# A change to a kernel

A Trainium2 kernel in Tile for eight cores. Each change is traced through the code before it is run; then its result is given, and at the end why.

## The inputs

From the reference program:

~~~python
D_MODEL = 1024
BATCH = 1
SEQ = 512
DEPTH = 2
DEC_BATCH = 1
DEC_SEQ = 1024
PAST_LEN = 128
HEAD_DIM = 64
GRID_W = 64
A_HEADS = 8
A_KV_HEADS = 2
A_ROPE_THETA = 10000.0
A_Q_BLOCK = 128
B_HEADS = 8
B_PATTERNS = ((128, 1), (512, 4), (2048, 16))
B_ROPE_THETA = 500000.0
B_ROPE_DIMS = HEAD_DIM // 4
B_Q_BLOCK = 64
C_HEADS = 12
C_WIN_H = 8
C_WIN_W = 16
D_GROUPS = 4
D_GROUP_DIM = 64
A_WIDTH = A_HEADS * HEAD_DIM
A_KV_WIDTH = A_KV_HEADS * HEAD_DIM
B_WIDTH = B_HEADS * HEAD_DIM
C_WIDTH = C_HEADS * HEAD_DIM
D_WIDTH = D_GROUPS * D_GROUP_DIM
AB_SPLITS = (A_WIDTH, A_KV_WIDTH, A_KV_WIDTH, A_WIDTH, B_WIDTH, B_WIDTH, B_WIDTH, B_WIDTH)
AB_IN = sum(AB_SPLITS)
AB_OUT = A_WIDTH + B_WIDTH
CD_SPLITS = (C_WIDTH, C_WIDTH, C_WIDTH, C_WIDTH, D_WIDTH, D_WIDTH)
CD_IN = sum(CD_SPLITS)
CD_OUT = C_WIDTH + D_WIDTH
N_EVEN = (DEPTH + 1) // 2
N_ODD = DEPTH // 2
EPS = 1e-6
NEG_INF = -1e30
kernel_name = 'hybrid_bidir_encoder_two_groups'
_drawn_inputs = setup_float32
def setup_float32(seed: int = 0) -> dict:
    key = jax.random.key(0)
    ks = jax.random.split(key, 16)
    f32 = jnp.float32
    d = D_MODEL
    return {
        'x_prompt': jax.random.normal(ks[0], (BATCH, SEQ, d), f32),
        'x_sample': jax.random.normal(ks[1], (DEC_BATCH, DEC_SEQ, d), f32),
        'c_prompt': jax.random.normal(ks[2], (BATCH, d), f32),
        'c_sample': jax.random.normal(ks[3], (DEC_BATCH, d), f32),
        'pre_g': 1.0 + 0.1 * jax.random.normal(ks[4], (DEPTH, d), f32),
        'post_g': 1.0 + 0.1 * jax.random.normal(ks[5], (DEPTH, d), f32),
        'ada_w': 0.3 * d ** -0.5 * jax.random.normal(ks[6], (DEPTH, d, 3 * d), f32),
        'ada_b': 0.01 * jax.random.normal(ks[7], (DEPTH, 3 * d), f32),
        'w_in_ab': d ** -0.5 * jax.random.normal(ks[8], (N_EVEN, d, AB_IN), f32),
        'w_out_ab': AB_OUT ** -0.5 * jax.random.normal(ks[9], (N_EVEN, AB_OUT, d), f32),
        'qn_a': 1.0 + 0.1 * jax.random.normal(ks[10], (N_EVEN, HEAD_DIM), f32),
        'kn_a': 1.0 + 0.1 * jax.random.normal(ks[11], (N_EVEN, HEAD_DIM), f32),
        'w_in_cd': d ** -0.5 * jax.random.normal(ks[12], (N_ODD, d, CD_IN), f32),
        'w_out_cd': CD_OUT ** -0.5 * jax.random.normal(ks[13], (N_ODD, CD_OUT, d), f32),
        'rpb_c': 0.1 * jax.random.normal(ks[14], (N_ODD, C_HEADS, 2 * C_WIN_H - 1, 2 * C_WIN_W - 1), f32),
        'lin_d': D_WIDTH ** -0.5 * jax.random.normal(ks[15], (N_ODD, D_WIDTH, D_WIDTH), f32),
    }
def setup_float32(seed=0):
    import zlib
    import numpy as np
    out = dict(_drawn_inputs(seed))
    spreads = {}
    factors = {'ada_b': 3.288, 'qn_a': 8.0, 'kn_a': 8.0, 'rpb_c': 8.0}
    for name, (base, spread) in spreads.items():
        noise = np.random.default_rng([zlib.crc32(name.encode()), seed]).standard_normal(out[name].shape)
        drawn = base * np.exp(spread * noise) if base else spread * noise
        out[name] = __import__('jax').numpy.asarray(drawn.astype(out[name].dtype))
    for name, factor in factors.items():
        out[name] = (out[name] * factor).astype(out[name].dtype)
    return out
def setup_inputs():
    return {k: jnp.asarray(v).astype(jnp.bfloat16) for k, v in setup_float32(0).items()}
~~~

## The kernel

This version passes the check below.

~~~python
import math
import numpy as np
import ml_dtypes
from concourse import mybir
import concourse.bass as bass
BF = mybir.dt.bfloat16
F32 = mybir.dt.float32
AF = mybir.ActivationFunctionType
AX = mybir.AxisListType
OP = mybir.AluOpType
NEG = -1e30
EPS = 1e-6
G8 = [list(range(8))]
def input_shard_spec():
    return {
        "ada_w": (None, None, ("core_a", "core_b", "hbm")),
        "ada_b": (None, ("core_a", "core_b", "hbm")),
    }
def _bf(a):
    return np.ascontiguousarray(np.asarray(a, np.float64)).astype(np.float32).astype(ml_dtypes.bfloat16)
def _ln2_pair():
    best = None
    for ka in range(128):
        a = 1.0 + ka / 128.0
        b = float(_bf([math.log(2.0) / a])[0])
        e = abs(a * b - math.log(2.0))
        if best is None or e < best[0]:
            best = (e, a, b)
    return best[1], best[2]
def _consts():
    I = np.eye(128)
    J = I[::-1]
    la, lb = _ln2_pair()
    c = {}
    c["I"] = I
    c["NI"] = -I
    c["J"] = J
    c["IA"] = la * I
    c["ONE"] = np.ones((128, 128))
    o64 = np.zeros((128, 128))
    o64[:64, :64] = 1.0 / 64
    o64[64:, 64:] = 1.0 / 64
    c["O64"] = o64
    RA = np.zeros((64, 64))
    for d in range(64):
        base = d - d % 32
        RA[base + (d % 32 + 16) % 32, d] = 1
    RB = np.zeros((64, 64))
    for d in range(16):
        RB[(d + 8) % 16, d] = 1
    Z = np.zeros((64, 64))
    c["R1"] = np.block([[RA, Z], [Z, RB]])
    c["R2"] = np.block([[RB, Z], [Z, RA]])
    k = np.arange(64)
    C64 = np.cos(2 * np.pi * np.outer(k, k) / 64) / 8
    S64 = np.sin(2 * np.pi * np.outer(k, k) / 64) / 8
    c["C64"] = np.block([[C64, Z], [Z, C64]])
    c["S64"] = np.block([[S64, Z], [Z, S64]])
    p = np.arange(128)[:, None]
    f = np.arange(384)[None, :] - 64
    c["BM"] = np.where((f >= p) & (f <= p + 128), 0.0, NEG)
    def m23(R, ch):
        tq = 512 * ch + 4 * np.arange(128)
        tk = 4 * np.arange(16 * R)
        d = np.abs(tq[:, None] - tk[None, :])
        cnt = (d <= 256).astype(int) + (d % 16 == 0)
        return np.choose(cnt, [NEG, 0.0, lb])
    c["M23S"] = np.concatenate([m23(16, 0), m23(16, 1)], 1)
    c["M23P"] = m23(8, 0)
    pos = np.arange(1024)
    row, col = pos // 64, pos % 64
    inva = 10000.0 ** (-np.arange(0, 32, 2) / 32)
    invb = 500000.0 ** (-np.arange(0, 16, 2) / 16)
    cA = np.zeros((64, 1024)); sA = np.zeros((64, 1024))
    cB = np.ones((64, 1024)); sB = np.zeros((64, 1024))
    for d in range(64):
        ang = (row if d < 32 else col) * inva[d % 16]
        cA[d] = np.cos(ang)
        sA[d] = np.sin(ang) * (-1 if d % 32 < 16 else 1)
    for d in range(16):
        ang = pos * invb[d % 8]
        cB[d] = np.cos(ang)
        sB[d] = np.sin(ang) * (-1 if d < 8 else 1)
    c["COS1"] = np.concatenate([cA, cB]); c["SIN1"] = np.concatenate([sA, sB])
    c["COS2"] = np.concatenate([cB, cA]); c["SIN2"] = np.concatenate([sB, sA])
    def order(R):
        if R == 16:
            return [(i // 8, i % 8) for i in range(128)]
        return [((i % 64) // 8, 8 * (i // 64) + i % 8) for i in range(128)]
    def cmask(R):
        cb = 128 // R
        od = order(R)
        krev = np.array([od[127 - i][0] for i in range(128)])
        kcev = np.array([od[127 - i][1] for i in range(128)])
        out = []
        def blk(qb, kb, edge):
            ccols = []
            for qr, qc in od:
                r0 = min(max(qr - 4, 0), R - 8)
                rv = (krev >= r0) & (krev < r0 + 8)
                Q = qb * cb + qc
                K = kb * cb + kcev
                c0 = min(max(Q - 8, 0), 48) if edge else Q - 8
                cv = (K >= c0) & (K < c0 + 16)
                ccols.append(np.where(rv & cv, 0.0, NEG))
            return np.stack(ccols, 1)
        for dlt in (-1, 0, 1):
            out.append(blk(100 + dlt, 100, False))
        nb = 64 // cb
        for qb, kb in ((0, 0), (0, 1), (nb - 1, nb - 2), (nb - 1, nb - 1)):
            out.append(blk(qb, kb, True))
        return np.concatenate(out, 1)
    c["CMS"] = cmask(16)
    c["CMP"] = cmask(8)
    return c
_C = _consts()
_SMALL = ["I", "NI", "J", "IA", "ONE", "O64", "R1", "R2", "C64", "S64", "BM", "M23S", "M23P"]
_ROPE = ["COS1", "SIN1", "COS2", "SIN2"]
_CM = ["CMS", "CMP"]
def _dft():
    tS = np.array([w * 64 + r * 8 + c for r in range(8) for w in range(16) for c in range(8)])
    tP = np.array([w * 64 + r * 8 + c for r in range(8) for w in range(8) for c in range(8)])
    aS = 2 * np.pi * ((tS[:, None] * tS[None, :]) % 1024) / 1024
    aP = 2 * np.pi * ((tP[:, None] * tP[None, :]) % 512) / 512
    S = np.stack([np.cos(aS), -np.sin(aS)]) / 32.0
    P = np.stack([np.cos(aP), -np.sin(aP)]) / math.sqrt(512.0)
    return _bf(S), _bf(P)
def kernel(tc, ins, outs):
    nc = tc.nc
    V, A_, P_, T_, S_ = nc.vector, nc.scalar, nc.gpsimd, nc.tensor, nc.sync
    pid = nc.partition_id()
    from contextlib import ExitStack
    es = ExitStack()
    sb = es.enter_context(tc.tile_pool(name="sb", bufs=1))
    wk = es.enter_context(tc.tile_pool(name="wk", bufs=2))
    pp = es.enter_context(tc.tile_pool(name="pp", bufs=2, space=bass.MemoryType.PSUM))
    def ps_s():
        return pp.tile([128, 1024], F32, tag="s", name="ps_s")
    def ps_o():
        return pp.tile([128, 512], F32, tag="o", name="ps_o")
    def ps_p(dt=F32, n=512):
        return pp.tile([128, n], dt, tag="p", name="ps_p")
    def mm(out, l, r, st=True, sp=True, skip=False):
        T_.matmul(out, lhsT=l, rhs=r, start=st, stop=sp, skip_group_check=skip)
    XP = sb.tile([64, 1024], BF, tag="XP", name="XP")
    S_.dma_start(out=XP[:], in_=ins["x_prompt"][0].rearrange("(r c) d -> r c d", c=64)[:, bass.ds(pid * 8, 8), :])
    XS = sb.tile([128, 1024], BF, tag="XS", name="XS")
    S_.dma_start(out=XS[:], in_=ins["x_sample"][0].rearrange("(r c) d -> r c d", c=64)[:, bass.ds(pid * 8, 8), :])
    widths = {k: _C[k].shape[1] for k in _SMALL}
    tot = sum(widths.values())
    cst_d = nc.inline_tensor(_bf(np.concatenate([_C[k] for k in _SMALL], 1)), name="cst_small")
    cst = sb.tile([128, tot], BF, name="cst")
    A_.dma_start(out=cst[:], in_=cst_d[:, :])
    K = {}
    o = 0
    for k in _SMALL:
        K[k] = cst[:, o:o + widths[k]]
        o += widths[k]
    vr = sb.tile([54, 128], BF, name="vr")
    A_.dma_start(out=vr[0:8, :], in_=ins["c_prompt"][0].rearrange("(k p) -> k p", p=128))
    A_.dma_start(out=vr[8:16, :], in_=ins["c_sample"][0].rearrange("(k p) -> k p", p=128))
    A_.dma_start(out=vr[16:32, :], in_=ins["pre_g"].rearrange("l (k p) -> (l k) p", p=128))
    A_.dma_start(out=vr[32:48, :], in_=ins["post_g"].rearrange("l (k p) -> (l k) p", p=128))
    A_.dma_start(out=vr[48:54, :], in_=ins["ada_b"].rearrange("l (k p) -> (l k) p", p=128))
    adwt = sb.tile([128, 2, 8, 384], BF, tag="DS", name="adwt")
    adw = [adwt[:, 0], adwt[:, 1]]
    A_.dma_start(out=adw[0], in_=ins["ada_w"][0].rearrange("(k p) c -> p k c", p=128))
    gq = sb.tile([128, 1], F32, name="gq")
    gk = sb.tile([128, 1], F32, name="gk")
    gqb = sb.tile([128, 1], BF, name="gqb")
    gkb = sb.tile([128, 1], BF, name="gkb")
    V.memset(gqb[:], 1.0)
    V.memset(gkb[:], 1.0)
    S_.dma_start(out=gqb[0:64, :], in_=ins["qn_a"][0].rearrange("(p o) -> p o", o=1))
    S_.dma_start(out=gkb[64:128, :], in_=ins["kn_a"][0].rearrange("(p o) -> p o", o=1))
    V.tensor_scalar(gq[:], gqb[:], 0.125, None, op0=OP.mult)
    V.tensor_copy(gk[:], gkb[:])
    epst = sb.tile([128, 1], F32, name="epst")
    V.memset(epst[:], EPS)
    W0 = sb.tile([128, 8, 512], BF, tag="W", name="W0")
    wab = ins["w_in_ab"][0].rearrange("(k p) c -> p k c", p=128)
    kv = pid // 4
    offs = [(0, pid), (1280, pid), (1792, pid), (512, kv), (768, pid), (2816, pid), (640, kv), (2304, pid)]
    for i, (o, m) in enumerate(offs):
        S_.dma_start(out=W0[:, :, i * 64:i * 64 + 64], in_=wab[:, :, bass.ds(m * 64 + o, 64)])
    rope_d = nc.inline_tensor(_bf(np.concatenate([_C[k] for k in _ROPE], 1)), name="cst_rope")
    rope = sb.tile([128, 4, 1024], BF, tag="rope", name="rope")
    S_.dma_start(out=rope[:], in_=rope_d[:, :].rearrange("p (a b) -> p a b", a=4))
    xT = sb.tile([128, 3, 8, 64], BF, tag="xT", name="xT")
    pt = ps_p(BF, 1024)
    for k in range(8):
        T_.transpose(pt[:, k * 64:(k + 1) * 64], XP[:, k * 128:(k + 1) * 128], K["I"][0:64, 0:64])
    V.tensor_copy(xT[:, 0], pt[:, 0:512].rearrange("p (k t) -> p k t", k=8))
    pt2 = ps_p(BF, 1024)
    for k in range(8):
        T_.transpose(pt2[:, k * 128:(k + 1) * 128], XS[:, k * 128:(k + 1) * 128], K["I"])
    for h in range(2):
        V.tensor_copy(xT[:, 1 + h], pt2[:].rearrange("p (k h t) -> p h k t", k=8, h=2)[:, h])
    def rinv_of(src, nm):
        sq = wk.tile([128, 8, 64], BF, tag="sq", name="sq")
        A_.activation(sq[:], src, AF.Square)
        ps = ps_p()
        for k in range(8):
            mm(ps[:, 0:64], K["ONE"], sq[:, k, :], k == 0, k == 7)
        r = wk.tile([128, 64], F32, tag="rinv", name="rinv")
        A_.activation(r[:], ps[:, 0:64], AF.Ln, bias=epst[:], scale=1.0 / 1024)
        A_.activation(r[:], r[:], AF.Exp, scale=-0.5)
        return r
    def bc_tok(r):
        return r[:].unsqueeze(1).broadcast_to([128, 8, 64])
    ev = sb.tile([128, 3, 8, 512], BF, tag="ev", name="ev")
    def gather(c, src):
        with tc.collective(replica_groups=G8, shared_outs=[ev[:, c]], sems=1) as cc:
            inc = cc.remote_dma_broadcast_einops(ev[:, c], src[:].rearrange("p k t -> p (k t)"), remote_sem=cc.sems[0],
                                                 repeat="R p f -> S p R f")
            cc.wait_inc(cc.sems[0], inc, acquire=[ev[:, c]])
    for c in range(3):
        r = rinv_of(xT[:, c], f"x{c}")
        xn = wk.tile([128, 8, 64], BF, tag="xn", name="xn", bufs=3)
        V.tensor_tensor(xn[:], xT[:, c], bc_tok(r), op=OP.mult)
        gather(c, xn)
    pv = ps_p(BF, 1024)
    T_.transpose(pv[:, 0:54], vr[:], K["I"][0:54, 0:54])
    vec = sb.tile([128, 54], F32, name="vec")
    V.tensor_copy(vec[:], pv[:, 0:54])
    cx = sb.tile([128, 16], F32, name="cx")
    V.tensor_scalar(cx[:], vec[:, 0:16], -40.0, None, op0=OP.max)
    cs = sb.tile([128, 16], F32, name="cs")
    A_.activation(cs[:], cx[:], AF.Exp, scale=-1.0)
    V.tensor_scalar(cs[:], cs[:], 1.0, None, op0=OP.add)
    V.reciprocal(cs[:], cs[:])
    csl = sb.tile([128, 2, 8], BF, name="csl")
    V.tensor_tensor(csl[:].rearrange("p a b -> p (a b)"), cs[:], cx[:], op=OP.mult)
    mods = []
    for l in range(2):
        if l == 1:
            A_.dma_start(out=adw[1], in_=ins["ada_w"][1].rearrange("(k p) c -> p k c", p=128))
        ps = ps_p()
        for b in range(3):
            for k in range(8):
                mm(ps[:, b * 2:b * 2 + 2], adw[l][:, k, b * 128:(b + 1) * 128], csl[:, :, k], k == 0, k == 7)
        mine = sb.tile([128, 3, 2], F32, name=f"mm{l}")
        V.tensor_tensor(mine[:], ps[:, 0:6].rearrange("p (b c) -> p b c", c=2),
                        vec[:, 48 + 3 * l:51 + 3 * l].unsqueeze(2).broadcast_to([128, 3, 2]), op=OP.add)
        allm = sb.tile([128, 8, 6], F32, name=f"ma{l}")
        with tc.collective(replica_groups=G8, shared_outs=[allm[:]], sems=1) as cc:
            inc = cc.remote_dma_broadcast_einops(allm[:], mine[:].rearrange("p b c -> p (b c)"), remote_sem=cc.sems[0],
                                                 repeat="R p f -> S p R f")
            cc.wait_inc(cc.sems[0], inc, acquire=[allm[:]])
        mv = allm[:].rearrange("p r (b c) -> p (r b) c", c=2)
        sh = mv[:, 0:8, :]
        Aw = sb.tile([128, 8, 2], F32, name=f"Aw{l}")
        V.tensor_scalar(Aw[:], mv[:, 8:16, :], 1.0, None, op0=OP.add)
        V.tensor_tensor(Aw[:], Aw[:], vec[:, 16 + 8 * l:24 + 8 * l].unsqueeze(2).broadcast_to([128, 8, 2]), op=OP.mult)
        Gw = sb.tile([128, 8, 2], F32, name=f"Gw{l}")
        V.tensor_tensor(Gw[:], mv[:, 16:24, :], vec[:, 32 + 8 * l:40 + 8 * l].unsqueeze(2).broadcast_to([128, 8, 2]), op=OP.mult)
        mods.append((sh, Aw, Gw))
    def aug(nm, n, one):
        t = sb.tile([65, n], BF, name=nm)
        if one:
            P_.memset(t[64:65, :], 1.0)
        return t
    NS = [512, 1024]
    qA = [aug(f"qA{s}", NS[s], False) for s in range(2)]
    qB = [aug(f"qB{s}", NS[s], False) for s in range(2)]
    kA = [aug(f"kA{s}", NS[s], True) for s in range(2)]
    kB = [aug(f"kB{s}", NS[s], True) for s in range(2)]
    VA = sb.tile([128, 12, 128], BF, name="VA")
    VB = sb.tile([128, 12, 128], BF, name="VB")
    VN = sb.tile([128, 12, 128], BF, tag="VN", name="VN")
    P_.memset(VA[:, :, 64:128], 1.0)
    P_.memset(VB[:, :, 0:64], 1.0)
    P_.memset(VN[:, :, 0:64], 1.0)
    gt = [sb.tile([128, NS[s]], BF, name=f"gt{s}") for s in range(2)]
    lg = [sb.tile([128, NS[s]], F32, name=f"lg{s}") for s in range(2)]
    def nview(t, c):
        return t if c == 0 else t[:, 512 * (c - 1):512 * c]
    def sview(t, c):
        if c == 0:
            return t.rearrange("p (r t) -> p r t", t=64)
        return t.rearrange("p (r h t) -> p h r t", h=2, t=64)[:, c - 1]
    def blk64(ap):
        return ap.rearrange("p (r t) -> p r t", t=64)
    def proj(rhs, W, col):
        ps = ps_p()
        for k in range(8):
            mm(ps[:], W[:, k, col:col + 128], rhs(k), k == 0, k == 7)
        return ps
    def gate_evac(ps, gv, lv):
        V.tensor_scalar(gv, ps, -40.0, None, op0=OP.max)
        A_.activation(lv, gv, AF.Exp, scale=-1.0)
        A_.activation(lv, lv, AF.Ln, bias=1.0)
    hn2 = sb.tile([128, 2, 8, 512], BF, tag="Wo1", name="hn2")
    def l0_project(c):
        s = 0 if c == 0 else 1
        h = 0 if c < 2 else 1
        sh, Aw, _ = mods[0]
        hn = hn2[:, c % 2]
        for k in range(8):
            V.tensor_scalar(hn[:, k, :].rearrange("p (w r c) -> p w r c", w=8, r=8),
                            ev[:, c, :, k * 64:(k + 1) * 64].rearrange("p r (w c) -> p w r c", w=8),
                            Aw[:, k, s:s + 1], sh[:, k, s:s + 1], op0=OP.mult, op1=OP.add)
        rhs = lambda k: hn[:, k, :]
        rinv = wk.tile([128, 512], F32, tag="rq", name="rq")
        for i, (col, g, Rn, lo) in enumerate(((0, gq, "R1", 0), (128, gk, "R2", 64))):
            ps = proj(rhs, W0, col)
            sq = wk.tile([128, 512], BF, tag="sqq", name="sqq")
            A_.activation(sq[lo:lo + 64, :], ps[lo:lo + 64, :], AF.Square)
            qs = wk.tile([128, 512], BF, tag="qs", name="qs")
            V.tensor_scalar(qs[:], ps[:], g[:], None, op0=OP.mult)
            mq = ps_p()
            mm(mq[lo:lo + 64, :], K["O64"][lo:lo + 64, lo:lo + 64], sq[lo:lo + 64, :])
            A_.activation(rinv[lo:lo + 64, :], mq[lo:lo + 64, :], AF.Ln, bias=epst[lo:lo + 64, :])
            A_.activation(rinv[lo:lo + 64, :], rinv[lo:lo + 64, :], AF.Exp, scale=-0.5)
            pr = ps_p()
            mm(pr[:], K[Rn], qs[:])
            cosv = rope[:, 2 * i, h * 512:(h + 1) * 512]
            sinv = rope[:, 2 * i + 1, h * 512:(h + 1) * 512]
            t1 = wk.tile([128, 512], F32, tag="t1", name="t1")
            V.tensor_tensor(t1[:], qs[:], cosv, op=OP.mult)
            t2 = wk.tile([128, 512], F32, tag="t2", name="t2")
            V.tensor_tensor(t2[:], pr[:], sinv, op=OP.mult)
            la, lb = (0, 64) if i == 0 else (64, 0)
            da, db = (qA, qB) if i == 0 else (kA, kB)
            V.tensor_tensor(nview(db[s][0:64], c), t1[lb:lb + 64], t2[lb:lb + 64], op=OP.add)
            P_.tensor_tensor(t1[la:la + 64], t1[la:la + 64], t2[la:la + 64], op=OP.add)
            V.tensor_tensor(nview(da[s][0:64], c), t1[la:la + 64], rinv[la:la + 64], op=OP.mult)
        pv_ = ps_p()
        for q in range(4):
            for k in range(8):
                mm(pv_[:, q * 128:(q + 1) * 128], hn[:, k, q:512:4], W0[:, k, 384:512], k == 0, k == 7)
        pvv = pv_[:].rearrange("p (q d) -> p q d", q=4)
        A_.copy(VA[:, 4 * c:4 * c + 4, 0:64], pvv[:, :, 0:64])
        V.tensor_copy(VB[:, 4 * c:4 * c + 4, 64:128], pvv[:, :, 64:128])
        pn = ps_p()
        for j in range(4):
            for k in range(8):
                mm(pn[:, j * 64:(j + 1) * 64], hn[:, k, j * 128:(j + 1) * 128], W0[:, k, 448:512], k == 0, k == 7)
        A_.copy(VN[:, 4 * c:4 * c + 4, 64:128], pn[:, 0:256].rearrange("p (q d) -> p q d", q=4))
        gate_evac(proj(rhs, W0, 256)[:], nview(gt[s], c), nview(lg[s], c))
    mx = wk
    def rows_to(dst, mt, n0, n):
        for i in range(n):
            mm(dst[64:65, i * 128:(i + 1) * 128], mt[:, n0 + i:n0 + i + 1], K["NI"])
    def attnA(s):
        n = NS[s]
        vt0 = 0 if s == 0 else 4
        nt = n // 128
        m = mx.tile([128, 8], BF, tag="mA", name="mA")
        for i in range(nt):
            ps = ps_s()
            for j in range(n // 512):
                mm(ps[:, j * 512:(j + 1) * 512], qA[s][0:64, i * 128:(i + 1) * 128], kA[s][0:64, j * 512:(j + 1) * 512])
            V.reduce_max(m[:, i:i + 1], ps[:, 0:n], axis=AX.X)
        for b in range(n // 512):
            pr = ps_p()
            rows_to(pr, m, 4 * b, 4)
            A_.copy(qA[s][64:65, b * 512:(b + 1) * 512], pr[64:65, :])
        os_ = [ps_o() for _ in range(n // 512)]
        for t in range(nt):
            c, q = t // 4, t % 4
            ps = ps_s()
            for j in range(n // 512):
                mm(ps[:, j * 512:(j + 1) * 512], kA[s][:, 512 * c + q:512 * c + 512:4], qA[s][:, j * 512:(j + 1) * 512])
            pT = wk.tile([128, 1024], BF, tag="pT", name="pT", bufs=4)
            A_.activation(pT[:, 0:n], ps[:, 0:n], AF.Exp)
            for j in range(n // 512):
                mm(os_[j][:], VA[:, vt0 + t, :], pT[:, j * 512:(j + 1) * 512], t == 0, t == nt - 1)
        return os_
    r1row = sb.tile([65, 1024], BF, name="r1row")
    def attnB(s):
        n = NS[s]
        R = n // 64
        nt = n // 128
        nh = n // 512
        vt0 = 0 if s == 0 else 4
        m1 = mx.tile([128, 8], BF, tag="mB1", name="mB1")
        m2 = mx.tile([128, 8], BF, tag="mB2", name="mB2")
        q_, k_ = qB[s], kB[s]
        W = 16 * R
        def win(j):
            w = min(max(2 * j - 1, 0), R - 4)
            return w * 64, (w - (2 * j - 1)) * 64 + 64
        def cls(t, q, g=None):
            return t[:, q:n:4] if g is None else t[:, 512 * g + q:512 * g + 512:4]
        mk = (lambda c: K["M23S"][:, c * 256:(c + 1) * 256]) if s == 1 else (lambda c: K["M23P"])
        for g in range(nh):
            ps = ps_s()
            for jj in range(4):
                j = 4 * g + jj
                w, bo = win(j)
                o = ps[:, jj * 256:(jj + 1) * 256]
                mm(o, q_[0:64, 128 * j:128 * j + 128], k_[0:64, w:w + 256], True, False)
                mm(o, K["I"], K["BM"][:, bo:bo + 256], False, True)
            V.reduce_max(m1[:, 4 * g:4 * g + 4], ps[:].rearrange("p (a b) -> p a b", a=4), axis=AX.X)
            ps = ps_s()
            for q in range(4):
                o = ps[:, q * W:(q + 1) * W]
                mm(o, cls(q_[0:64], q, g), cls(k_[0:64], q), True, False)
                mm(o, K["IA"], mk(g), False, True)
            V.reduce_max(m2[:, 4 * g:4 * g + 4], ps[:, 0:4 * W].rearrange("p (a b) -> p a b", a=4), axis=AX.X)
        for g in range(nh):
            pr = ps_p()
            rows_to(pr, m1, 4 * g, 4)
            A_.copy(r1row[64:65, g * 512:(g + 1) * 512], pr[64:65, :])
            pr = ps_p()
            rows_to(pr, m2, 4 * g, 4)
            qv = q_[64:65, g * 512:(g + 1) * 512].rearrange("p (i q) -> p q i", q=4)
            V.tensor_tensor(qv, pr[64:65, :].rearrange("p (q i) -> p q i", q=4),
                            r1row[64:65, g * 512:(g + 1) * 512].rearrange("p (i q) -> p q i", q=4), op=OP.min)
        os_ = [ps_o() for _ in range(nh)]
        first = [True] * nh
        for g in range(nh):
            ps = ps_s()
            for q in range(4):
                o = ps[:, q * W:(q + 1) * W]
                mm(o, cls(k_, q, g), cls(q_, q), True, False)
                mm(o, K["IA"], mk(g), False, True)
            pT = wk.tile([128, 1024], BF, tag="pT", name="pT", bufs=4)
            A_.activation(pT[:, 0:4 * W], ps[:, 0:4 * W], AF.Exp)
            for q in range(4):
                for b in range(nh):
                    mm(os_[b][:, q:512:4], VB[:, vt0 + 4 * g + q, :], pT[:, q * W + b * 128:q * W + b * 128 + 128],
                       first[b], False, True)
                    first[b] = False
        for g in range(nh):
            ps = ps_s()
            for jj in range(4):
                j = 4 * g + jj
                w, bo = win(j)
                o = ps[:, jj * 256:(jj + 1) * 256]
                mm(o, k_[:, 128 * j:128 * j + 128], q_[:, w:w + 256], True, False)
                mm(o, K["I"], K["BM"][:, bo:bo + 256], False, True)
            pT = wk.tile([128, 1024], BF, tag="pT", name="pT", bufs=4)
            A_.activation(pT[:], ps[:], AF.Exp)
            for jj in range(4):
                j = 4 * g + jj
                w, _ = win(j)
                for b in range(nh):
                    x0, x1_ = max(w, 512 * b), min(w + 256, 512 * b + 512)
                    if x1_ <= x0:
                        continue
                    last = all(max(win(j2)[0], 512 * b) >= min(win(j2)[0] + 256, 512 * b + 512) for j2 in range(j + 1, nt))
                    mm(os_[b][:, x0 - 512 * b:x1_ - 512 * b], VN[:, vt0 + j, :],
                       pT[:, jj * 256 + x0 - w:jj * 256 + x1_ - w], False, last, True)
        return os_
    def stash(s, os_, lo):
        ld, ot = stg[s]
        for b, o in enumerate(os_):
            A_.activation(ld[lo:lo + 64, b * 512:(b + 1) * 512], o[64 - lo:128 - lo, :], AF.Ln)
            V.tensor_copy(ot[lo:lo + 64, b * 512:(b + 1) * 512], o[lo:lo + 64, :])
    stg = [(sb.tile([128, NS[s]], F32, name=f"ld{s}"), sb.tile([128, NS[s]], BF, name=f"ot{s}")) for s in range(2)]
    def mix(s, sel=None):
        ld, ot = stg[s]
        n = NS[s]
        mt = [sb.tile([128, 512], BF, tag=f"mx{s}{b}", name=f"mx{s}{b}") for b in range(n // 512)]
        for b in range(n // 512):
            sl = slice(b * 512, (b + 1) * 512)
            if sel is None:
                P_.tensor_tensor(ld[:, sl], ld[:, sl], lg[s][:, sl], op=OP.add)
            else:
                V.scalar_tensor_tensor(ld[:, sl], ld[:, sl], sel[:], lg[s][:, sl], op0=OP.mult, op1=OP.add)
            e = wk.tile([128, 512], BF, tag="eg", name="eg")
            A_.activation(e[:], ld[:, sl], AF.Exp, scale=-1.0)
            V.tensor_tensor(e[:], e[:], gt[s][:, sl], op=OP.mult)
            if sel is None:
                V.tensor_tensor(mt[b][:].rearrange("p (r w c) -> p w r c", r=8, w=8),
                                ot[:, sl].rearrange("p (w r c) -> p w r c", r=8, w=8),
                                e[:].rearrange("p (w r c) -> p w r c", r=8, w=8), op=OP.mult)
            elif s == 0:
                V.tensor_tensor(mt[0][:], ot[:, sl], e[:], op=OP.mult)
            else:
                for h in range(2):
                    V.tensor_tensor(mt[h][:, 256 * b:256 * b + 256].rearrange("p (r t) -> p r t", t=64),
                                    ot[:, sl].rearrange("p (r h t) -> p h r t", h=2, t=64)[:, h],
                                    e[:].rearrange("p (r h t) -> p h r t", h=2, t=64)[:, h], op=OP.mult)
        return mt
    def a2a(src, c):
        rc = sb.tile([128, 8, 64], BF, tag=f"rc{c}", name=f"rc{c}")
        with tc.collective(replica_groups=G8, shared_outs=[rc[:]], sems=1) as cc:
            inc = cc.remote_dma_broadcast_einops(rc[:], src[:].rearrange("p (r t) -> p r t", r=8),
                                                 remote_sem=cc.sems[0], rearrange="R P S F -> S P R F")
            cc.wait_inc(cc.sems[0], inc, acquire=[rc[:]])
        return rc
    Wo = [sb.tile([128, 8, 1024], BF, tag="Wo0", name="Wo0"), None]
    def load_wo(l, src):
        for half in range(2):
            S_.dma_start(out=Wo[l][64 * half:64 * half + 64], in_=src[0, 512 * half:512 * half + 512, :].rearrange("(r p) d -> p r d", p=64))
    def out_proj(l, rc, c, xres, xout):
        s = 0 if c == 0 else 1
        _, _, Gw = mods[l]
        y = ps_p()
        for i in range(8):
            for r in range(8):
                mm(y[:, i * 64:(i + 1) * 64], Wo[l][:, r, i * 128:(i + 1) * 128], rc[:, r, :], r == 0, r == 7)
        yv = y[:].rearrange("p (i t) -> p i t", i=8)
        rv = rinv_of(yv, "y")
        t = wk.tile([128, 8, 64], F32, tag="t1", name="yt")
        V.tensor_tensor(t[:], yv, bc_tok(rv), op=OP.mult)
        for i in range(8):
            V.scalar_tensor_tensor(xout[:, i, :], t[:, i, :], Gw[:, i, s:s + 1], xres[:, i, :], op0=OP.mult, op1=OP.add)
    x1 = sb.tile([128, 3, 8, 64], BF, name="x1")
    def next_norm(c):
        s = 0 if c == 0 else 1
        sh, Aw, _ = mods[1]
        r = rinv_of(x1[:, c], "n")
        t = wk.tile([128, 8, 64], F32, tag="t1", name="yt")
        V.tensor_tensor(t[:], x1[:, c], bc_tok(r), op=OP.mult)
        h = wk.tile([128, 8, 64], BF, tag="xn", name="xn", bufs=3)
        for k in range(8):
            V.tensor_scalar(h[:, k, :], t[:, k, :], Aw[:, k, s:s + 1], sh[:, k, s:s + 1], op0=OP.mult, op1=OP.add)
        return h
    for c in range(3):
        l0_project(c)
    load_wo(0, ins["w_out_ab"])
    W1 = sb.tile([128, 8, 512], BF, tag="W", name="W1")
    wcd = ins["w_in_cd"][0].rearrange("(k p) c -> p k c", p=128)
    hi = pid // 4
    lo4 = pid % 4
    offs1 = [pid * 64, lo4 * 64 + 512, pid * 64 + 768, lo4 * 64 + 1280, pid * 64 + 2304,
             pid * 64 + 2816 + hi * 256, pid * 64 + 1536, lo4 * 64 + 2048]
    for i, o in enumerate(offs1):
        S_.dma_start(out=W1[:, :, i * 64:i * 64 + 64], in_=wcd[:, :, bass.ds(o, 64)])
    WUU = sb.tile([128, 2, 2048], BF, tag="DS", name="WUU")
    WU = WUU[:, 0].rearrange("p (k c) -> p k c", k=8)
    S_.dma_start(out=WU, in_=wcd[:, :, 3072:3328])
    LIN = sb.tile([128, 2, 64], BF, name="LIN")
    S_.dma_start(out=LIN[:], in_=ins["lin_d"][0].rearrange("(t p) e -> p t e", p=128)[:, :, bass.ds(lo4 * 64, 64)])
    seld = nc.inline_tensor(np.array([[1, 0]] * 4 + [[0, 1]] * 4, np.float32), name="cst_sel")
    selt = sb.tile([128, 2], F32, name="selt")
    V.memset(selt[:, 0:1], 1.0)
    V.memset(selt[:, 1:2], 0.0)
    S_.dma_start(out=selt[64:128, :], in_=seld[bass.ds(pid, 1), :].broadcast_to([64, 2]))
    sel, nsel = selt[:, 0:1], selt[:, 1:2]
    pm = ps_p()
    for t in range(2):
        mm(pm[:, t * 128:t * 128 + 64], K["C64"], LIN[:, t, :])
        mm(pm[:, t * 128 + 64:t * 128 + 128], K["S64"], LIN[:, t, :])
    MF = sb.tile([128, 2, 128], BF, name="MF")
    V.tensor_copy(MF[:].rearrange("p a b -> p (a b)"), pm[:, 0:256])
    WUT = WUU[:, 1].rearrange("p (t d) -> p t d", t=2)
    for t in range(2):
        pu = ps_p(BF, 1024)
        for k in range(8):
            T_.transpose(pu[:, k * 128:(k + 1) * 128], WU[:, k, t * 128:(t + 1) * 128], K["I"])
        A_.copy(WUT[:, t], pu[:])
    WD = sb.tile([128, 8, 128], BF, name="WD")
    for hh in range(2):
        pw = ps_p()
        for kk in range(4):
            k = 4 * hh + kk
            for t in range(2):
                mm(pw[:, kk * 128:(kk + 1) * 128], WUT[:, t, k * 128:(k + 1) * 128], MF[:, t, :], t == 0, t == 1)
        A_.copy(WD[:, 4 * hh:4 * hh + 4, :].rearrange("p a b -> p (a b)"), pw[:])
    cm_d = nc.inline_tensor(_bf(np.concatenate([_C[k] for k in _CM], 1)), name="cst_cm")
    cm = sb.tile([128, 2, 896], BF, name="cm")
    S_.dma_start(out=cm[:], in_=cm_d[:, :].rearrange("p (a b) -> p a b", a=2))
    TB = []
    for u in range(2):
        rp = sb.tile([1, 15, 31], BF, name=f"rp{u}")
        hsel = pid if u == 0 else lo4 + 8
        S_.dma_start(out=rp[:], in_=ins["rpb_c"][0, bass.ds(hsel, 1)])
        pad = sb.tile([1, 36, 64], BF, tag="pad", name=f"pad{u}")
        P_.memset(pad[:], 0.0)
        P_.tensor_copy(pad[:, 8:23, 0:31], rp[:, ::-1, ::-1])
        scr = nc.dram_tensor(f"rpb_scr{u}", [36 * 64], BF, kind="Internal")
        S_.dma_start(out=scr[:].rearrange("(o f) -> o f", o=1), in_=pad[:].rearrange("o a b -> o (a b)"))
        tb = []
        for s in range(2):
            R = 8 if s == 0 else 16
            cb = 128 // R
            T = sb.tile([128, R * 64], BF, tag="Tt", name=f"T{u}{s}")
            if s == 1:
                S_.dma_start(out=T[:], in_=bass.AP(scr, 0, [[64, 16], [1, 8], [1, R * 64]]))
            else:
                for a in range(2):
                    S_.dma_start(out=T[64 * a:64 * a + 64, :], in_=bass.AP(scr, 8 * 64 - 16 + 8 * a, [[64, 8], [1, 8], [1, R * 64]]))
            B = sb.tile([128, 896], BF, tag=(("XP", "XS")[s] if u == 0 else f"TB{u}{s}"), name=f"TB{u}{s}")
            mrow = cm[:, 1 - s]
            Tv = T[:].rearrange("p (w g c) -> p g w c", g=8, c=8)
            gpb = cb // 8
            def addm(sl, g0, ng):
                P_.tensor_tensor(B[:, sl].rearrange("p (g w c) -> p g w c", w=R, c=8), Tv[:, g0:g0 + ng],
                                 mrow[:, sl].rearrange("p (g w c) -> p g w c", w=R, c=8), op=OP.add)
            addm(slice(0, 384), 0, 3 * gpb)
            for i, d in enumerate((1, 0, 2, 1)):
                addm(slice(384 + i * 128, 512 + i * 128), d * gpb, gpb)
            tb.append(B)
        TB.append(tb)
    dS, dP = _dft()
    dS_d = nc.inline_tensor(dS.reshape(2048, 1024), name="cst_dfts")
    dP_d = nc.inline_tensor(dP.reshape(1024, 512), name="cst_dftp")
    DS = [sb.tile([128, 2, 8, 512], BF, tag=("DS", "Wo0")[b], name=f"DS{b}") for b in range(2)]
    DP = sb.tile([128, 2, 4, 512], BF, tag="rope", name="DP")
    for a in range(2):
        for b in range(2):
            S_.dma_start(out=DS[b][:, a], in_=dS_d[a * 1024:(a + 1) * 1024, b * 512:(b + 1) * 512].rearrange("(k p) f -> p k f", p=128))
        S_.dma_start(out=DP[:, a], in_=dP_d[a * 512:(a + 1) * 512, :].rearrange("(k p) f -> p k f", p=128))
    Wo[1] = sb.tile([128, 8, 1024], BF, tag="Wo1", name="Wo1")
    load_wo(1, ins["w_out_cd"])
    def l0_finish(s):
        stash(s, attnA(s), 0)
        stash(s, attnB(s), 64)
        mt = mix(s)
        for c in ([0] if s == 0 else [1, 2]):
            rc = a2a(mt[0 if s == 0 else c - 1], c)
            out_proj(0, rc, c, xT[:, c], x1[:, c])
            gather(c, next_norm(c))
    l0_finish(0)
    l0_finish(1)
    VZ = sb.tile([128, 12, 128], BF, tag="VN", name="VZ")
    def l1_project(c):
        s = 0 if c == 0 else 1
        rhs = lambda k: ev[:, c, :, k * 64:(k + 1) * 64]
        for col, (d0, d1), sc in ((0, (qA, qB), 0.125), (128, (kA, kB), 1.0)):
            ps = proj(rhs, W1, col)
            V.tensor_scalar(sview(d0[s][0:64], c), blk64(ps[0:64]), sc, None, op0=OP.mult)
            A_.activation(sview(d1[s][0:64], c), blk64(ps[64:128]), AF.Copy, scale=sc)
        gate_evac(blk64(proj(rhs, W1, 256)[:]), sview(gt[s][:], c), sview(lg[s][:], c))
    def l1_values(s):
        for i0 in range(0, 4 if s == 0 else 8, 4):
            vt = i0 if s == 0 else 4 + i0
            p1 = ps_p()
            p2 = ps_p()
            for i in range(4):
                for k in range(8):
                    for a in range(2):
                        l = ev[:, 0, 2 * i + a, k * 64:(k + 1) * 64] if s == 0 else ev[:, 1 + a, i0 + i, k * 64:(k + 1) * 64]
                        mm(p1[64 * a:64 * a + 64, i * 128:(i + 1) * 128], l, W1[:, k, 384:512], k == 0, k == 7)
                        mm(p2[64 * a:64 * a + 64, i * 128:(i + 1) * 128], l, WD[:, k, :], k == 0, k == 7)
            pvv = p1[:].rearrange("p (q d) -> p q d", q=4)
            A_.copy(VA[:, vt:vt + 4, 0:64], pvv[:, :, 0:64])
            V.tensor_copy(VB[:, vt:vt + 4, 64:128], pvv[:, :, 64:128])
            V.tensor_copy(VZ[:, vt:vt + 4, :], p2[:].rearrange("p (q d) -> p q d", q=4))
    def attnC(s, u):
        n = NS[s]
        nb = n // 128
        q, k = (qA[s], kA[s]) if u == 0 else (qB[s], kB[s])
        Vt = VA if u == 0 else VB
        vt0 = 0 if s == 0 else 4
        B = TB[u][s]
        def bt(qb, kb):
            if qb == 0:
                i = 3 + kb
            elif qb == nb - 1:
                i = 5 + kb - (nb - 2)
            else:
                i = qb - kb + 1
            return B[:, i * 128:(i + 1) * 128]
        nbr = [[j for j in (r - 1, r, r + 1) if 0 <= j < nb] for r in range(nb)]
        m = mx.tile([128, 8], BF, tag="mA", name="mA")
        for r in range(nb):
            ps = ps_s()
            for i, kb in enumerate(nbr[r]):
                o = ps[:, i * 128:(i + 1) * 128]
                mm(o, q[0:64, r * 128:(r + 1) * 128], k[0:64, kb * 128:(kb + 1) * 128], True, False)
                mm(o, bt(r, kb), K["J"], False, True)
            V.reduce_max(m[:, r:r + 1], ps[:, 0:128 * len(nbr[r])], axis=AX.X)
        for b in range(n // 512):
            pr = ps_p()
            rows_to(pr, m, 4 * b, 4)
            A_.copy(q[64:65, b * 512:(b + 1) * 512], pr[64:65, :])
        pTs = []
        os_ = [ps_o() for _ in range(n // 512)]
        def pvq(r):
            o = os_[r // 4][:, (r % 4) * 128:(r % 4 + 1) * 128]
            for i, kb in enumerate(nbr[r]):
                j = nbr[kb].index(r)
                mm(o, Vt[:, vt0 + kb, :], pTs[kb][:, j * 128:(j + 1) * 128], i == 0, i == len(nbr[r]) - 1)
        for r in range(nb):
            ps = ps_s()
            for i, qb in enumerate(nbr[r]):
                o = ps[:, i * 128:(i + 1) * 128]
                mm(o, k[:, r * 128:(r + 1) * 128], q[:, qb * 128:(qb + 1) * 128], True, False)
                mm(o, K["J"], bt(qb, r), False, True)
            pT = wk.tile([128, 384], BF, tag="pT", name="pC", bufs=4)
            A_.activation(pT[:, 0:128 * len(nbr[r])], ps[:, 0:128 * len(nbr[r])], AF.Exp)
            pTs.append(pT)
            if r > 0:
                pvq(r - 1)
        pvq(nb - 1)
        return os_
    def fourier(s):
        D = [DP] if s == 0 else DS
        nb = NS[s] // 128
        vt0 = 0 if s == 0 else 4
        _, ot = stg[s]
        for b in range(NS[s] // 512):
            o = ps_o()
            for r in range(nb):
                for a in range(2):
                    mm(o[64:128, :], VZ[:, vt0 + r, a * 64:a * 64 + 64], D[b][:, a, r, :],
                       r == 0 and a == 0, r == nb - 1 and a == 1)
            sl = slice(b * 512, (b + 1) * 512)
            V.tensor_scalar(ot[64:128, sl], ot[64:128, sl], sel[64:128], None, op0=OP.mult)
            V.scalar_tensor_tensor(ot[64:128, sl], o[64:128, :], nsel[64:128], ot[64:128, sl], op0=OP.mult, op1=OP.add)
    x2 = sb.tile([128, 3, 8, 64], BF, tag="xT", name="x2")
    def finish_out(c):
        pt_ = ps_p(BF, 1024)
        for k in range(8):
            T_.transpose(pt_[0:64, k * 128:(k + 1) * 128], x2[:, c, k, :], K["I"])
        fm = wk.tile([64, 1024], BF, tag="fm", name="fm", bufs=2)
        V.tensor_copy(fm[:], pt_[0:64, :])
        fin = sb.tile([64, 8, 1024], BF, tag="ev" if c < 2 else "DS", name=f"fin{c}")
        with tc.collective(replica_groups=G8, shared_outs=[fin[:]], sems=1) as cc:
            inc = cc.remote_dma_broadcast_einops(fin[:], fm[:], remote_sem=cc.sems[0], repeat="R p f -> S p R f")
            cc.wait_inc(cc.sems[0], inc, acquire=[fin[:]])
        dst = outs[0] if c == 0 else outs[1]
        base = 0 if c < 2 else 512
        dv = dst[0, base:base + 512, :].rearrange("(w c) d -> w c d", c=64)
        for r in range(8):
            eng = S_ if r % 2 == 0 else A_
            eng.dma_start(out=dv[:, r * 8:r * 8 + 8, :], in_=fin[:, r, :])
    def l1_finish(s):
        stash(s, attnC(s, 0), 0)
        stash(s, attnC(s, 1), 64)
        fourier(s)
        mt = mix(s, sel)
        for c in ([0] if s == 0 else [1, 2]):
            rc = a2a(mt[0 if s == 0 else c - 1], c)
            out_proj(1, rc, c, x1[:, c], x2[:, c])
            finish_out(c)
    l1_project(0)
    l1_values(0)
    l1_project(1)
    l1_project(2)
    l1_values(1)
    l1_finish(0)
    l1_finish(1)
    es.close()
~~~

## The check

Each version is built for the chip and then run in the instruction-level simulator with its race detector on. The run must end, and the outputs must be finite and agree with the reference within bounds. A version can fail by a data race, a semaphore race, a deadlock, NaN or inf, wrong values, a read of memory that it has not written, or a refusal by the build. The simulator fills memory that was never written with NaN and refuses most reads of bytes that still belong to an earlier tile. Tile gives a tile its slot at its first write; tiles of one tag take their slots in the order in which the code first writes them, while other ready work may be reordered; a deadlock over slots is found when the kernel is built.

## Change 1, to the kernel above

~~~diff
--- before.py
+++ after.py
@@ -114,8 +114,9 @@
     c["CMP"] = cmask(8)
     return c
 _C = _consts()
-_SMALL = ["I", "NI", "J", "IA", "ONE", "O64", "R1", "R2", "C64", "S64", "BM", "M23S", "M23P"]
-_ROPE = ["COS1", "SIN1", "COS2", "SIN2"]
+_FIRST = ["I", "ONE"]
+_SMALL = ["O64", "R1", "NI", "IA", "BM", "M23S", "M23P", "J", "C64", "S64"]
+_ROPE = ["COS1", "SIN1"]
 _CM = ["CMS", "CMP"]
 def _dft():
     tS = np.array([w * 64 + r * 8 + c for r in range(8) for w in range(16) for c in range(8)])
@@ -134,6 +135,11 @@
     sb = es.enter_context(tc.tile_pool(name="sb", bufs=1))
     wk = es.enter_context(tc.tile_pool(name="wk", bufs=2))
     pp = es.enter_context(tc.tile_pool(name="pp", bufs=2, space=bass.MemoryType.PSUM))
+    A_.preload_act_table_set("natural_log_exp_and_others")
+    def after(ins_, dep):
+        tc.add_manual_dep(ins_.ins, dep.ins.name, mybir.DependencyInfo(mybir.DependencyClass.Sync, mybir.DependencyReason.DATA),
+                          reason="load order")
+        return ins_
     def ps_s():
         return pp.tile([128, 1024], F32, tag="s", name="ps_s")
     def ps_o():
@@ -141,21 +147,23 @@
     def ps_p(dt=F32, n=512):
         return pp.tile([128, n], dt, tag="p", name="ps_p")
     def mm(out, l, r, st=True, sp=True, skip=False):
-        T_.matmul(out, lhsT=l, rhs=r, start=st, stop=sp, skip_group_check=skip)
+        return T_.matmul(out, lhsT=l, rhs=r, start=st, stop=sp, skip_group_check=skip)
     XP = sb.tile([64, 1024], BF, tag="XP", name="XP")
     S_.dma_start(out=XP[:], in_=ins["x_prompt"][0].rearrange("(r c) d -> r c d", c=64)[:, bass.ds(pid * 8, 8), :])
     XS = sb.tile([128, 1024], BF, tag="XS", name="XS")
     S_.dma_start(out=XS[:], in_=ins["x_sample"][0].rearrange("(r c) d -> r c d", c=64)[:, bass.ds(pid * 8, 8), :])
-    widths = {k: _C[k].shape[1] for k in _SMALL}
-    tot = sum(widths.values())
-    cst_d = nc.inline_tensor(_bf(np.concatenate([_C[k] for k in _SMALL], 1)), name="cst_small")
-    cst = sb.tile([128, tot], BF, name="cst")
-    A_.dma_start(out=cst[:], in_=cst_d[:, :])
     K = {}
-    o = 0
-    for k in _SMALL:
-        K[k] = cst[:, o:o + widths[k]]
-        o += widths[k]
+    def load_consts(eng, names, nm):
+        ws = [_C[k].shape[1] for k in names]
+        d = nc.inline_tensor(_bf(np.concatenate([_C[k] for k in names], 1)), name="cst_" + nm)
+        t = sb.tile([128, sum(ws)], BF, name="cst" + nm)
+        i = eng.dma_start(out=t[:], in_=d[:, :])
+        o = 0
+        for k, w in zip(names, ws):
+            K[k] = t[:, o:o + w]
+            o += w
+        return i
+    load_consts(A_, _FIRST, "first")
     vr = sb.tile([54, 128], BF, name="vr")
     A_.dma_start(out=vr[0:8, :], in_=ins["c_prompt"][0].rearrange("(k p) -> k p", p=128))
     A_.dma_start(out=vr[8:16, :], in_=ins["c_sample"][0].rearrange("(k p) -> k p", p=128))
@@ -172,7 +180,7 @@
     V.memset(gqb[:], 1.0)
     V.memset(gkb[:], 1.0)
     S_.dma_start(out=gqb[0:64, :], in_=ins["qn_a"][0].rearrange("(p o) -> p o", o=1))
-    S_.dma_start(out=gkb[64:128, :], in_=ins["kn_a"][0].rearrange("(p o) -> p o", o=1))
+    S_.dma_start(out=gkb[0:64, :], in_=ins["kn_a"][0].rearrange("(p o) -> p o", o=1))
     V.tensor_scalar(gq[:], gqb[:], 0.125, None, op0=OP.mult)
     V.tensor_copy(gk[:], gkb[:])
     epst = sb.tile([128, 1], F32, name="epst")
@@ -180,12 +188,13 @@
     W0 = sb.tile([128, 8, 512], BF, tag="W", name="W0")
     wab = ins["w_in_ab"][0].rearrange("(k p) c -> p k c", p=128)
     kv = pid // 4
-    offs = [(0, pid), (1280, pid), (1792, pid), (512, kv), (768, pid), (2816, pid), (640, kv), (2304, pid)]
+    offs = [(0, pid), (1280, pid), (512, kv), (1792, pid), (768, pid), (2816, pid), (640, kv), (2304, pid)]
     for i, (o, m) in enumerate(offs):
         S_.dma_start(out=W0[:, :, i * 64:i * 64 + 64], in_=wab[:, :, bass.ds(m * 64 + o, 64)])
+    load_consts(S_, _SMALL, "small")
     rope_d = nc.inline_tensor(_bf(np.concatenate([_C[k] for k in _ROPE], 1)), name="cst_rope")
-    rope = sb.tile([128, 4, 1024], BF, tag="rope", name="rope")
-    S_.dma_start(out=rope[:], in_=rope_d[:, :].rearrange("p (a b) -> p a b", a=4))
+    rope = sb.tile([128, 2, 1024], BF, name="rope")
+    S_.dma_start(out=rope[:], in_=rope_d[:, :].rearrange("p (a b) -> p a b", a=2))
     xT = sb.tile([128, 3, 8, 64], BF, tag="xT", name="xT")
     pt = ps_p(BF, 1024)
     for k in range(8):
@@ -232,9 +241,9 @@
     csl = sb.tile([128, 2, 8], BF, name="csl")
     V.tensor_tensor(csl[:].rearrange("p a b -> p (a b)"), cs[:], cx[:], op=OP.mult)
     mods = []
-    for l in range(2):
+    def mod_l(l):
         if l == 1:
-            A_.dma_start(out=adw[1], in_=ins["ada_w"][1].rearrange("(k p) c -> p k c", p=128))
+            after(S_.dma_start(out=adw[1], in_=ins["ada_w"][1].rearrange("(k p) c -> p k c", p=128)), marks[0])
         ps = ps_p()
         for b in range(3):
             for k in range(8):
@@ -255,6 +264,7 @@
         Gw = sb.tile([128, 8, 2], F32, name=f"Gw{l}")
         V.tensor_tensor(Gw[:], mv[:, 16:24, :], vec[:, 32 + 8 * l:40 + 8 * l].unsqueeze(2).broadcast_to([128, 8, 2]), op=OP.mult)
         mods.append((sh, Aw, Gw))
+    mod_l(0)
     def aug(nm, n, one):
         t = sb.tile([65, n], BF, name=nm)
         if one:
@@ -284,8 +294,9 @@
     def proj(rhs, W, col):
         ps = ps_p()
         for k in range(8):
-            mm(ps[:], W[:, k, col:col + 128], rhs(k), k == 0, k == 7)
+            lastmm[0] = mm(ps[:], W[:, k, col:col + 128], rhs(k), k == 0, k == 7)
         return ps
+    lastmm = [None]
     def gate_evac(ps, gv, lv):
         V.tensor_scalar(gv, ps, -40.0, None, op0=OP.max)
         A_.activation(lv, gv, AF.Exp, scale=-1.0)
@@ -301,9 +312,9 @@
                             ev[:, c, :, k * 64:(k + 1) * 64].rearrange("p r (w c) -> p w r c", w=8),
                             Aw[:, k, s:s + 1], sh[:, k, s:s + 1], op0=OP.mult, op1=OP.add)
         rhs = lambda k: hn[:, k, :]
-        rinv = wk.tile([128, 512], F32, tag="rq", name="rq")
-        for i, (col, g, Rn, lo) in enumerate(((0, gq, "R1", 0), (128, gk, "R2", 64))):
+        for i, (col, g, Rn, lo) in enumerate(((0, gq, "R1", 0), (128, gk, "R1", 0))):
             ps = proj(rhs, W0, col)
+            rinv = wk.tile([64, 512], F32, tag="rq", name="rq")
             sq = wk.tile([128, 512], BF, tag="sqq", name="sqq")
             A_.activation(sq[lo:lo + 64, :], ps[lo:lo + 64, :], AF.Square)
             qs = wk.tile([128, 512], BF, tag="qs", name="qs")
@@ -314,13 +325,13 @@
             A_.activation(rinv[lo:lo + 64, :], rinv[lo:lo + 64, :], AF.Exp, scale=-0.5)
             pr = ps_p()
             mm(pr[:], K[Rn], qs[:])
-            cosv = rope[:, 2 * i, h * 512:(h + 1) * 512]
-            sinv = rope[:, 2 * i + 1, h * 512:(h + 1) * 512]
+            cosv = rope[:, 0, h * 512:(h + 1) * 512]
+            sinv = rope[:, 1, h * 512:(h + 1) * 512]
             t1 = wk.tile([128, 512], F32, tag="t1", name="t1")
             V.tensor_tensor(t1[:], qs[:], cosv, op=OP.mult)
             t2 = wk.tile([128, 512], F32, tag="t2", name="t2")
             V.tensor_tensor(t2[:], pr[:], sinv, op=OP.mult)
-            la, lb = (0, 64) if i == 0 else (64, 0)
+            la, lb = 0, 64
             da, db = (qA, qB) if i == 0 else (kA, kB)
             V.tensor_tensor(nview(db[s][0:64], c), t1[lb:lb + 64], t2[lb:lb + 64], op=OP.add)
             P_.tensor_tensor(t1[la:la + 64], t1[la:la + 64], t2[la:la + 64], op=OP.add)
@@ -483,9 +494,9 @@
             cc.wait_inc(cc.sems[0], inc, acquire=[rc[:]])
         return rc
     Wo = [sb.tile([128, 8, 1024], BF, tag="Wo0", name="Wo0"), None]
-    def load_wo(l, src):
+    def load_wo(l, src, dep):
         for half in range(2):
-            S_.dma_start(out=Wo[l][64 * half:64 * half + 64], in_=src[0, 512 * half:512 * half + 512, :].rearrange("(r p) d -> p r d", p=64))
+            after(S_.dma_start(out=Wo[l][64 * half:64 * half + 64], in_=src[0, 512 * half:512 * half + 512, :].rearrange("(r p) d -> p r d", p=64)), dep)
     def out_proj(l, rc, c, xres, xout):
         s = 0 if c == 0 else 1
         _, _, Gw = mods[l]
@@ -510,9 +521,12 @@
         for k in range(8):
             V.tensor_scalar(h[:, k, :], t[:, k, :], Aw[:, k, s:s + 1], sh[:, k, s:s + 1], op0=OP.mult, op1=OP.add)
         return h
+    marks = []
     for c in range(3):
         l0_project(c)
-    load_wo(0, ins["w_out_ab"])
+        marks.append(lastmm[0])
+    load_wo(0, ins["w_out_ab"], marks[0])
+    mod_l(1)
     W1 = sb.tile([128, 8, 512], BF, tag="W", name="W1")
     wcd = ins["w_in_cd"][0].rearrange("(k p) c -> p k c", p=128)
     hi = pid // 4
@@ -520,12 +534,12 @@
     offs1 = [pid * 64, lo4 * 64 + 512, pid * 64 + 768, lo4 * 64 + 1280, pid * 64 + 2304,
              pid * 64 + 2816 + hi * 256, pid * 64 + 1536, lo4 * 64 + 2048]
     for i, o in enumerate(offs1):
-        S_.dma_start(out=W1[:, :, i * 64:i * 64 + 64], in_=wcd[:, :, bass.ds(o, 64)])
+        after(S_.dma_start(out=W1[:, :, i * 64:i * 64 + 64], in_=wcd[:, :, bass.ds(o, 64)]), marks[1])
     WUU = sb.tile([128, 2, 2048], BF, tag="DS", name="WUU")
     WU = WUU[:, 0].rearrange("p (k c) -> p k c", k=8)
-    S_.dma_start(out=WU, in_=wcd[:, :, 3072:3328])
+    after(S_.dma_start(out=WU, in_=wcd[:, :, 3072:3328]), marks[1])
     LIN = sb.tile([128, 2, 64], BF, name="LIN")
-    S_.dma_start(out=LIN[:], in_=ins["lin_d"][0].rearrange("(t p) e -> p t e", p=128)[:, :, bass.ds(lo4 * 64, 64)])
+    after(S_.dma_start(out=LIN[:], in_=ins["lin_d"][0].rearrange("(t p) e -> p t e", p=128)[:, :, bass.ds(lo4 * 64, 64)]), marks[1])
     seld = nc.inline_tensor(np.array([[1, 0]] * 4 + [[0, 1]] * 4, np.float32), name="cst_sel")
     selt = sb.tile([128, 2], F32, name="selt")
     V.memset(selt[:, 0:1], 1.0)
@@ -554,12 +568,12 @@
         A_.copy(WD[:, 4 * hh:4 * hh + 4, :].rearrange("p a b -> p (a b)"), pw[:])
     cm_d = nc.inline_tensor(_bf(np.concatenate([_C[k] for k in _CM], 1)), name="cst_cm")
     cm = sb.tile([128, 2, 896], BF, name="cm")
-    S_.dma_start(out=cm[:], in_=cm_d[:, :].rearrange("p (a b) -> p a b", a=2))
+    after(S_.dma_start(out=cm[:], in_=cm_d[:, :].rearrange("p (a b) -> p a b", a=2)), marks[1])
     TB = []
     for u in range(2):
         rp = sb.tile([1, 15, 31], BF, name=f"rp{u}")
         hsel = pid if u == 0 else lo4 + 8
-        S_.dma_start(out=rp[:], in_=ins["rpb_c"][0, bass.ds(hsel, 1)])
+        after(S_.dma_start(out=rp[:], in_=ins["rpb_c"][0, bass.ds(hsel, 1)]), marks[1])
         pad = sb.tile([1, 36, 64], BF, tag="pad", name=f"pad{u}")
         P_.memset(pad[:], 0.0)
         P_.tensor_copy(pad[:, 8:23, 0:31], rp[:, ::-1, ::-1])
@@ -591,13 +605,13 @@
     dS_d = nc.inline_tensor(dS.reshape(2048, 1024), name="cst_dfts")
     dP_d = nc.inline_tensor(dP.reshape(1024, 512), name="cst_dftp")
     DS = [sb.tile([128, 2, 8, 512], BF, tag=("DS", "Wo0")[b], name=f"DS{b}") for b in range(2)]
-    DP = sb.tile([128, 2, 4, 512], BF, tag="rope", name="DP")
+    DP = sb.tile([128, 2, 4, 512], BF, name="DP")
     for a in range(2):
         for b in range(2):
-            S_.dma_start(out=DS[b][:, a], in_=dS_d[a * 1024:(a + 1) * 1024, b * 512:(b + 1) * 512].rearrange("(k p) f -> p k f", p=128))
-        S_.dma_start(out=DP[:, a], in_=dP_d[a * 512:(a + 1) * 512, :].rearrange("(k p) f -> p k f", p=128))
+            after(S_.dma_start(out=DS[b][:, a], in_=dS_d[a * 1024:(a + 1) * 1024, b * 512:(b + 1) * 512].rearrange("(k p) f -> p k f", p=128)), marks[1])
+        after(S_.dma_start(out=DP[:, a], in_=dP_d[a * 512:(a + 1) * 512, :].rearrange("(k p) f -> p k f", p=128)), marks[1])
     Wo[1] = sb.tile([128, 8, 1024], BF, tag="Wo1", name="Wo1")
-    load_wo(1, ins["w_out_cd"])
+    load_wo(1, ins["w_out_cd"], marks[2])
     def l0_finish(s):
         stash(s, attnA(s), 0)
         stash(s, attnB(s), 64)
~~~

### Trace

1. Hunks in order.
- `_FIRST`, `_SMALL`, `_ROPE`: constants are split in two groups; R2, COS2 and SIN2 are dropped.
- `A_.preload_act_table_set(...)` and the helper `after` are added.
- `mm` returns its instruction; `load_consts` makes tiles `cstfirst` and `cstsmall`.
- `gkb[0:64]` takes `kn_a`; `offs` swaps entries 2 and 3; `rope` becomes `[128, 2, 1024]` without a tag.
- The `for l` loop becomes `mod_l`, with `adw[1]` loaded from the sync queue behind `marks[0]`.
- `proj` records `lastmm[0]`.
- `l0_project`: R1 and lo = 0 for both trips, `rinv` is `[64, 512]` per trip, la, lb = 0, 64.
- `load_wo` and most of the later loads take a dependency on a mark; `mod_l(1)` moves behind the projections.
- `DP` loses `tag="rope"`.

2. Weight columns. `offs` is now (0,pid), (1280,pid), (512,kv), (1792,pid), and so on. From AB_SPLITS: qA starts at 0, kA at 512, vA at 640, gate A at 768, qB at 1280, kB at 1792, vB at 2304, gate B at 2816. W0 columns 128..191 now hold kA and 192..255 hold kB. In trip i = 1, `ps[0:64]` is kA and `ps[64:128]` is kB. R1 is block(RA, RB), which suits that order, and COS1/SIN1 are A on top of B. `gk` is kn_a on 0..63 and 1.0 on 64..127, from `V.memset(gkb[:], 1.0)`. Arithmetic agrees.

3. Is the rinv slice in bounds? `rinv[lo:lo + 64, :]` with lo = 0 is 0:64 of a 64-row tile. The product `t1[la:la + 64]` with `rinv[la:la + 64]` uses 0:64 twice, so both SBUF inputs start in one quadrant. `t1[lb:lb+64]` and `t2[lb:lb+64]` both start at 64. `mq[0:64]` takes `K["O64"][0:64, 0:64]`. In bounds, and legal for the engines used.

4. Is any constant name gone yet still read? Uses are I, ONE, O64, R1, NI, IA, BM, M23S, M23P, J, C64 and S64. `K["I"]` and `K["ONE"]` come from the first load; the rest come from `load_consts(S_, _SMALL, "small")`, which precedes `l0_project`. R2 appeared only in the replaced tuple. `rope[:, 0]` and `rope[:, 1]` match COS1 and SIN1. The two constant tiles have distinct explicit names, as the tiles of `aug` do, so they are not one slot.

5. Do the marks exist when needed, and can they close a cycle? `mod_l(0)` never reads `marks`. `marks = []` precedes `mod_l(1)`. `marks[c]` is the last matmul of the gate projection of chunk c. `adw[1]` waits on `marks[0]`; the sync queue before it holds x, `qn_a`, `kn_a`, W0, the small constants, rope and the `Wo[0]` load. No matmul up to `marks[0]` needs a later sync load. `WUU` follows `adwt` in tag DS, and `mod_l(1)`, the last reader of `adwt`, is written before `WUU`. `W1` waits on `marks[1]` and also on W0's release after chunk 2's projections. `load_wo(1)` waits on `marks[2]`, and `Wo1` on `hn2`. All these edges point backwards in code order.

6. Does `mod_l(1)` come before its reader? `mods[1]` is first read in `next_norm`, called from `l0_finish`, after `mod_l(1)`. The collective order is the same on every core.

7. Space. `rope` and `DP` shared one slot of 2·4·512·2 = 8192 bytes. Now there is rope at 2·1024·2 = 4096 plus DP at 8192, a growth of 4096. Dropping R2 returns 256. Net growth is 3840 bytes, so the total must be formed. Bytes per partition, new version, pool sb:
- DS, Wo0, Wo1: 3·16384 = 49152.
- ev 24576, running 73728; W 8192, 81920.
- rope 4096 and DP 8192, 94208.
- qA, qB, kA, kB: 4·3072 = 12288, 106496.
- VA, VB, VN: 9216, 115712.
- gt 3072 and lg 6144, 124928; ld 6144 and ot 3072, 134144.
- xT and x1: 6144, 140288; mx tiles 3072 and rc tiles 3072, 146432.
- Constants: 512 first (256 columns), and 1920 columns = 3840 small (7 names at 128, BM 384, M23S 512, M23P 128), 150784.
- XP and XS: 4096, 154880; r1row 2048 and WD 2048, 158976.
- cm 3584, TB10 and TB11 3584, 166144; pad 4608 and Tt 2048, 172800.
- MF 512, LIN 256, rp0 and rp1 930 each, vr 256, 175684.
- vec 216, cx 64, cs 64, csl 32, mm 48, ma 384, Aw and Gw 256, 176748; scalars and selt 24, 176772.

8. Pool wk: sq 2048, rinv 512, xn 3072, rq 4096, sqq 2048, qs 2048, t1 4096, t2 4096, m tiles 96, pT 8192, eg 2048, fm 4096, giving 36448. The narrower `rinv` saves no bytes, because a tile with fewer partitions still reserves its free bytes on all of them.

9. Sum: 176772 + 36448 = 213220 bytes without any padding. The Trainium skill's SBUF page gives 224 KiB active per partition less a 16 KiB descriptor scratch: about 208 KiB, 212992 bytes. The sum is 228 bytes over, and more with padding of the small tiles (about 350 bytes if rounded to 32). The version before was 209380 unpadded, inside the limit by 3612. Is anything double counted? The tags XP, XS, DS, Wo0, Wo1, W, VN, xT and ev were each taken once at their maximum, and pools live until `es.close()`. The overflow stands, by a thin margin.

10. Remaining places. The load of `adw[1]` writes the half of `adwt` that `adw[0]` does not use, and its reader follows in `mod_l`. PSUM tags are unchanged: s, o and p, two each. `rq` is now taken twice per chunk with two slots, and each is released after the product with `t1`. The inner workings of `preload_act_table_set` and `add_manual_dep` are not printed.

11. Weighing. The data flow of the swapped K half, the constants and the marks all hold. The deciding fact is the separate `DP` slot: `DP = sb.tile([128, 2, 4, 512], BF, name="DP")` carries the pools from about 204.5 KiB to about 208.2 KiB, over the 208 KiB left. That would be met at build, before any run. The doubt lies in the exact limit, which the page gives as approximate. The forecast is a refusal for lack of SBUF space.

Verdict before the run: the build refuses it (chance of passing: 24 in 100).

### Result

The version was refused by the build.

~~~text
ValueError: Not enough space for pool "wk" with 35.6875 kb per partition, max_allocated=0 in MemoryType.SB. There was 34.96875 kb per partition left
Pool allocated at kernel.py:158
~~~

## Trying a fix

Steps 7 to 11 found it. Pool "wk" wants 35.6875 kb, 36544 bytes, and 34.96875 kb, 35808, were left: 736 short. The separate `DP` slot set it off. A repair must free 736 bytes; sharing the slot with `rope` again frees 4096, since `rope` is dead when `DP` is read.

~~~diff
--- before.py
+++ after.py
@@ -194,5 +194,5 @@
     load_consts(S_, _SMALL, "small")
     rope_d = nc.inline_tensor(_bf(np.concatenate([_C[k] for k in _ROPE], 1)), name="cst_rope")
-    rope = sb.tile([128, 2, 1024], BF, name="rope")
+    rope = sb.tile([128, 2, 1024], BF, tag="rope", name="rope")
     S_.dma_start(out=rope[:], in_=rope_d[:, :].rearrange("p (a b) -> p a b", a=2))
     xT = sb.tile([128, 3, 8, 64], BF, tag="xT", name="xT")
@@ -606,5 +606,5 @@
     dP_d = nc.inline_tensor(dP.reshape(1024, 512), name="cst_dftp")
     DS = [sb.tile([128, 2, 8, 512], BF, tag=("DS", "Wo0")[b], name=f"DS{b}") for b in range(2)]
-    DP = sb.tile([128, 2, 4, 512], BF, name="DP")
+    DP = sb.tile([128, 2, 4, 512], BF, tag="rope", name="DP")
     for a in range(2):
         for b in range(2):
~~~

The shared slot takes 8192 bytes instead of 12288, so 39904 bytes are left for the 36544 of `wk`. The `DP` loads now also wait for the last reads of `rope` in chunk 2, which are written earlier and need no `DP`, so no cycle arises. The remaining risk is a fault hidden behind the refusal, in `add_manual_dep`, the table preload or the moved modulation. The marks and the swapped K half hold as traced. Chance of passing: 86 in 100.

The patched version passed the check.

The run confirms that one shared slot of 8192 bytes fits, and that the marks, the table preload and the moved `mod_l(1)` pass the check together; it proves none of them alone, and nothing ran on a chip. The patch cures the fault and gives up a `DP` load free of `rope`'s last reads. Tagging `pad` with `rope` instead is another place, untested.

## Why change 1 failed

All pools open together must fit in one partition. The rule is the message's own, with the Trainium skill's SBUF page giving the rough limit. Before the change, `tag="rope"` kept these lines inside it: the rotation tables are last read in the layer 0 projections, and the Fourier table is first written after them in code order, so one slot of 8192 bytes, the size of each at that point, served both.

On a chip. The build refuses this version, so no program exists and nothing reaches a chip.

The trace in hindsight. Steps 7 to 9 decided it, by the right cause, and hold. Recounted: `sb` is 176772 bytes, or 177024 with small tiles rounded to 32; with the 96 that the `m` tiles add in `wk`, step 9's padding of about 350 is 348. The padded sum exceeds 212992 by 576 where the message gives 736, so 160 bytes are not accounted for by the printed tiles. Step 11's doubt about the exact limit is settled as far as this version goes. The refusal left the mark edges and `preload_act_table_set` open; the patched version keeps them all and passes, so they cause no second fault that the check finds.

To carry over. When a change takes away a tag that two large tiles shared, add up every tag of all open SBUF pools per partition, each at its largest tile times its `bufs`, small tiles rounded up, and compare with what SBUF leaves.
